# A change to a kernel

A Trainium2 kernel in raw Bass for eight cores. Each change is traced through the code before it is run; then its result is given, and at the end why.

## The reference

~~~python
import jax, jax.numpy as jnp
from jax import lax
import numpy as np
D_MODEL = 1024
BATCH = 8
SEQ = 2048
DEPTH = 4
CHUNK = 64
Q_BLOCK = 128
EPS = 1e-6
NEG_INF = -1e30
FOX_HEADS = 8
FOX_HEAD_DIM = 64
FOX_WIDTH = FOX_HEADS * FOX_HEAD_DIM
CONV_WIDTH = D_MODEL - FOX_WIDTH
CONV_TAPS = 3
FOX_GATE_BIAS_MEAN = 2.0
AB_IN_COLS = 3 * FOX_WIDTH + FOX_HEADS + 3 * CONV_WIDTH
HGRN_HEADS = 8
HGRN_HEAD_DIM = D_MODEL // HGRN_HEADS
HGRN_WIDTH = HGRN_HEADS * HGRN_HEAD_DIM
C_IN_COLS = 4 * HGRN_WIDTH
FFN_HIDDEN = -(-8 * D_MODEL // (3 * 256)) * 256
N_AB_LAYERS = (DEPTH + 1) // 2
N_C_LAYERS = DEPTH // 2
kernel_name = "hybrid_fox_shortconv_hgrn2_trunk"
def rms_norm(x, g):
    xf = x.astype(jnp.float32)
    y = xf * lax.rsqrt(jnp.mean(xf * xf, axis=-1, keepdims=True) + EPS)
    return (y * g.astype(jnp.float32)).astype(x.dtype)
def forgetting_attention(q, k, v, f_logit):
    S = q.shape[1]
    scale = FOX_HEAD_DIM ** -0.5
    c = jnp.cumsum(jax.nn.log_sigmoid(f_logit.astype(jnp.float32)), axis=1)
    c = jnp.transpose(c, (0, 2, 1))
    outs = []
    for blk in range(S // Q_BLOCK):
        q0 = blk * Q_BLOCK
        q1 = q0 + Q_BLOCK
        s = jnp.einsum('bqhd,bkhd->bhqk', q[:, q0:q1], k[:, :q1],
                       preferred_element_type=jnp.float32) * scale
        s = s + c[:, :, q0:q1, None] - c[:, :, None, :q1]
        mask = (q0 + jnp.arange(Q_BLOCK))[:, None] >= jnp.arange(q1)[None, :]
        s = jnp.where(mask, s, NEG_INF)
        p = jax.nn.softmax(s, axis=-1)
        outs.append(jnp.einsum('bhqk,bkhd->bqhd', p.astype(v.dtype), v[:, :q1]))
    return jnp.concatenate(outs, axis=1)
def short_gated_conv(u_b, u_c, u_x, conv_w):
    S = u_x.shape[1]
    z = u_c * u_x
    zp = jnp.pad(z, ((0, 0), (CONV_TAPS - 1, 0), (0, 0)))
    y = conv_w[0] * zp[:, 0:S]
    for j in range(1, CONV_TAPS):
        y = y + conv_w[j] * zp[:, j:j + S]
    return u_b * y
def hgrn2_chunkwise(q, k, v, log_f):
    Bn, S, H, Dk = q.shape
    Dv = v.shape[-1]
    n = S // CHUNK
    def to_chunks(a):
        return jnp.transpose(a.reshape(Bn, n, CHUNK, H, a.shape[-1]), (1, 0, 3, 2, 4))
    qc, kc, vc, gc = to_chunks(q), to_chunks(k), to_chunks(v), to_chunks(log_f)
    causal = jnp.tril(jnp.ones((CHUNK, CHUNK), dtype=bool))
    def step(state, inp):
        qi, ki, vi, gi = inp
        b = jnp.cumsum(gi, axis=2)
        o_inter = jnp.einsum('bhtd,bhde->bhte', qi * jnp.exp(b), state)
        rel = jnp.where(causal[:, :, None], b[:, :, :, None, :] - b[:, :, None, :, :], -jnp.inf)
        a = jnp.einsum('bhtd,bhsd,bhtsd->bhts', qi, ki, jnp.exp(rel))
        o = o_inter + jnp.einsum('bhts,bhse->bhte', a, vi)
        b_last = b[:, :, -1]
        k_dec = ki * jnp.exp(b_last[:, :, None, :] - b)
        state = jnp.exp(b_last)[..., None] * state + jnp.einsum('bhsd,bhse->bhde', k_dec, vi)
        return state, o
    s0 = jnp.zeros((Bn, H, Dk, Dv), jnp.float32)
    _, o = lax.scan(step, s0, (qc, kc, vc, gc))
    return jnp.transpose(o, (1, 0, 3, 2, 4)).reshape(Bn, S, H, Dv)
def fox_conv_layer(h, w_in, f_bias, conv_w, w_out):
    Bn, S, _ = h.shape
    proj = h @ w_in
    cuts = [FOX_WIDTH, 2 * FOX_WIDTH, 3 * FOX_WIDTH, 3 * FOX_WIDTH + FOX_HEADS,
            3 * FOX_WIDTH + FOX_HEADS + CONV_WIDTH, 3 * FOX_WIDTH + FOX_HEADS + 2 * CONV_WIDTH]
    q, k, v, f_logit, u_b, u_c, u_x = jnp.split(proj, cuts, axis=-1)
    heads = lambda a: a.reshape(Bn, S, FOX_HEADS, FOX_HEAD_DIM)
    a_out = forgetting_attention(heads(q), heads(k), heads(v), f_logit + f_bias)
    a_out = a_out.reshape(Bn, S, FOX_WIDTH).astype(h.dtype)
    b_out = short_gated_conv(u_b, u_c, u_x, conv_w).astype(h.dtype)
    return (jnp.concatenate([a_out, b_out], axis=-1) @ w_out).astype(h.dtype)
def hgrn2_layer(h, w_in, lower_bound, head_norm, w_out):
    Bn, S, _ = h.shape
    proj = (h @ w_in).astype(jnp.float32)
    q, f_logit, i_in, g_out = jnp.split(proj, 4, axis=-1)
    f = lower_bound + (1.0 - lower_bound) * jax.nn.sigmoid(f_logit)
    log_f = jnp.log(f)
    k = 1.0 - f
    heads = lambda a: a.reshape(Bn, S, HGRN_HEADS, HGRN_HEAD_DIM)
    o = hgrn2_chunkwise(heads(q), heads(k), heads(i_in), heads(log_f))
    o = o * lax.rsqrt(jnp.mean(o * o, axis=-1, keepdims=True) + EPS)
    o = o * head_norm.astype(jnp.float32).reshape(HGRN_HEADS, HGRN_HEAD_DIM)
    o = o.reshape(Bn, S, HGRN_WIDTH) * jax.nn.silu(g_out)
    return (o.astype(h.dtype) @ w_out).astype(h.dtype)
def swiglu(h, w_in, w_out):
    gate, up = jnp.split(h @ w_in, 2, axis=-1)
    return ((jax.nn.silu(gate) * up) @ w_out).astype(h.dtype)
def setup_inputs(seed: int = 0) -> dict:
    key = jax.random.key(seed)
    ks = jax.random.split(key, 14)
    f32 = jnp.float32
    def w(k, shape, fan_in):
        return jax.random.normal(k, shape, f32) * (fan_in ** -0.5)
    def gain(k, shape):
        return 1.0 + 0.02 * jax.random.normal(k, shape, f32)
    return {
        "x": jax.random.normal(ks[0], (BATCH, SEQ, D_MODEL), f32),
        "norm_mix": gain(ks[1], (DEPTH, D_MODEL)),
        "norm_ffn": gain(ks[2], (DEPTH, D_MODEL)),
        "final_norm": gain(ks[3], (D_MODEL,)),
        "ab_w_in": w(ks[4], (N_AB_LAYERS, D_MODEL, AB_IN_COLS), D_MODEL),
        "fox_f_bias": FOX_GATE_BIAS_MEAN + 0.5 * jax.random.normal(ks[5], (N_AB_LAYERS, FOX_HEADS), f32),
        "conv_w": w(ks[6], (N_AB_LAYERS, CONV_TAPS, CONV_WIDTH), CONV_TAPS),
        "ab_w_out": w(ks[7], (N_AB_LAYERS, D_MODEL, D_MODEL), D_MODEL),
        "c_w_in": w(ks[8], (N_C_LAYERS, D_MODEL, C_IN_COLS), D_MODEL),
        "c_lower_bounds": 0.5 * jax.random.normal(ks[9], (N_C_LAYERS, HGRN_WIDTH), f32),
        "c_head_norm": gain(ks[10], (N_C_LAYERS, HGRN_WIDTH)),
        "c_w_out": w(ks[11], (N_C_LAYERS, HGRN_WIDTH, D_MODEL), HGRN_WIDTH),
        "ffn_w_in": w(ks[12], (DEPTH, D_MODEL, 2 * FFN_HIDDEN), D_MODEL),
        "ffn_w_out": w(ks[13], (DEPTH, FFN_HIDDEN, D_MODEL), FFN_HIDDEN),
    }
def reference(x, norm_mix, norm_ffn, final_norm, ab_w_in, fox_f_bias, conv_w, ab_w_out,
              c_w_in, c_lower_bounds, c_head_norm, c_w_out, ffn_w_in, ffn_w_out):
    lb = jax.nn.softmax(c_lower_bounds.astype(jnp.float32), axis=0)
    lb = jnp.cumsum(lb, axis=0) - lb[0]
    for layer in range(DEPTH):
        h = rms_norm(x, norm_mix[layer])
        j = layer // 2
        if layer % 2 == 0:
            mix = fox_conv_layer(h, ab_w_in[j], fox_f_bias[j], conv_w[j], ab_w_out[j])
        else:
            mix = hgrn2_layer(h, c_w_in[j], lb[j], c_head_norm[j], c_w_out[j])
        x = x + mix.astype(x.dtype)
        h = rms_norm(x, norm_ffn[layer])
        x = x + swiglu(h, ffn_w_in[layer], ffn_w_out[layer]).astype(x.dtype)
    return rms_norm(x, final_norm)
~~~

## The kernel

This version passes the check below. Parts that the changes do not touch are left out, as marked.

~~~python
import contextlib
import numpy as np
import concourse.bass as bass
import concourse.mybir as mybir
from concourse.bass_utils import run_bass_kernel_spmd
F32 = mybir.dt.float32
BF16 = mybir.dt.bfloat16
AF = mybir.ActivationFunctionType
ALU = mybir.AluOpType
S = 2048
D = 1024
NKC = 8
# ... lines 13 to 36 left out
K_ONES = 128
# ... lines 38 to 61 left out
        self.res = list(res)
class Tracker:
# ... lines 64 to 70 left out
    def _wait(self, eng, reads, writes):
# ... lines 72 to 77 left out
        for so, v in deps.items():
            if so is eng and eng.skip_self:
                continue
            if eng.waited.get(so, 0) >= v:
# ... lines 82 to 84 left out
    def op(self, eng, fn, reads=(), writes=()):
        if self.plan:
            return
        self._wait(eng, reads, writes)
        inst = fn()
        eng.cnt += 1
        inst.then_inc(eng.sem, 1)
        for r in reads:
            r.readers[eng] = eng.cnt
        for w in writes:
            w.writers[eng] = eng.cnt
    def dma(self, q, so, fn, reads=(), writes=()):
# ... lines 97 to 99 left out
        inst = fn()
# ... lines 101 to 106 left out
def flat_res(*items):
    out = []
    for it in items:
        if isinstance(it, Res):
            out.append(it)
        elif isinstance(it, Buf):
            out.extend(it.res)
        else:
            for x in it:
                out.extend(flat_res(x))
    return out
def build(layers, final, n_ab, n_c, n_ffn, comps=("mix", "ffn")):
    nc = bass.Bass("TRN2", target_bir_lowering=False)
    es = contextlib.ExitStack()
    T = Tracker()
# ... lines 122 to 140 left out
    with es:
        def sb(name, shape, dt):
            return es.enter_context(nc.sbuf_tensor(name, list(shape), dt))
# ... lines 144 to 150 left out
        hmid = sb("hmid", [128, 16], F32)
        gsc = sb("gsc", [128, 2, 3, 16], F32)
        ps = es.enter_context(nc.psum_tensor("ps", [128, 8, 512], F32))
        psf = ps[:, :, :].rearrange("p b c -> p (b c)")
        PE = Eng(nc, es, "pe", nc.tensor, skip_self=True)
        ACT = Eng(nc, es, "act", nc.scalar)
        DVE = Eng(nc, es, "dve", nc.vector)
# ... lines 158 to 173 left out
        bank = [Res(f"bank{i}") for i in range(8)]
        ring_res = [Res(f"ring{i}") for i in range(RING_BYTES // GRAN)]
        small_res = Res("small")
        deriv_res = Res("deriv")
        cst_res = Res("cst")
        hmid_res = Res("hmid")
# ... lines 180 to 192 left out
        onesb = cst[:, K_ONES:K_ONES + 128]
# ... lines 194 to 198 left out
        class WStream:
# ... lines 200 to 220 left out
            def _pump(self):
                while self.i_issue < len(self.plan):
                    key, src, a, b = self.plan[self.i_issue]
# ... lines 224 to 233 left out
                    dst = ring[:, off // 2:off // 2 + a * b]
                    res = ring_res[off // GRAN:(off + nb) // GRAN]
                    k = i % RING_SEMS
                    T.dma(POOL, ring_sems[k], lambda: nc.gpsimd.dma_start(out=dst, in_=src),
# ... lines 238 to 241 left out
            def get(self, key, src, a, b):
                if T.plan:
                    self.plan.append((key, src, a, b))
                    bf = Buf(ring[:, 0:a * b].rearrange("p (a b) -> p a b", a=a), [ring_res[0]])
                    bf.widx = -1
                    return bf
                i = self.i_get
                self.i_get += 1
                assert self.plan[i][0] == key, (self.plan[i][0], key)
                if i not in self.slots:
                    self._pump()
                return self.slots.pop(i)
# ... lines 254 to 263 left out
        def proj_fm(w, c0, m, banks):
            for kc in range(NKC):
                def fn():
                    inst = None
                    for tt in range(4):
                        inst = nc.tensor.matmul(ps[0:m, banks[tt], :], lhsT=w.ap[:, kc, c0:c0 + m],
                                                rhs=hT[:, kc, tt * 512:(tt + 1) * 512],
                                                start=(kc == 0), stop=(kc == NKC - 1))
                    return inst
                T.op(PE, fn, reads=flat_res(w, h_res[kc]), writes=[bank[b] for b in banks])
        def proj_tile(w, c0, m, b, t):
            def fn():
                inst = None
                for kc in range(NKC):
                    inst = nc.tensor.matmul(ps[0:m, b, :], lhsT=w.ap[:, kc, c0:c0 + m],
                                            rhs=hT[:, kc, t * 512:(t + 1) * 512],
                                            start=(kc == 0), stop=(kc == NKC - 1))
                return inst
            T.op(PE, fn, reads=flat_res(w, ht_res[t]), writes=[bank[b]])
        class Norm:
# ... lines 284 to 295 left out
            def ss(self, t, c):
# ... lines 297 to 304 left out
                if c == NKC - 1:
                    rs = self.rs[t % 2]
# ... lines 307 to 311 left out
            def apply(self, n=NKC):
                while self.todo and n:
                    n -= 1
                    t, c = self.todo.pop(0)
                    sl = slice(t * 512, (t + 1) * 512)
                    rs = self.rs[t % 2]
                    fin = self.gcol == C_GFIN
                    dst = xT if fin else hT
# ... lines 320 to 325 left out
            def store(self, t, c=0, n=NKC):
                sl = slice(t * 512, (t + 1) * 512)
# ... lines 328 to 330 left out
        class Ready:
            def __init__(self):
                self.left = []
            def need(self, t):
                while self.left and self.left[0][0] <= t:
                    self.left.pop(0)[1]()
            def hint(self):
                if len(self.left) == 1:
                    self.left.pop(0)[1]()
        def first_norm(gcol):
# ... lines 341 to 346 left out
            rd = Ready()
            rd.left = [(t, lambda t=t: tile(t)) for t in range(4)]
            return rd
        class OutProj:
# ... lines 351 to 355 left out
            def step(self, banks):
# ... lines 357 to 360 left out
                cs = slice((dc % 2) * 128, (dc % 2) * 128 + 128)
                nk = self.nk
                parts = [(0, nk)] if dc else [(0, nk - 1), (nk - 1, nk)]
                for j0, j1 in parts:
                    rr = [self.rhs(j, t) for j in range(j0, j1)]
                    def fn():
                        inst = None
                        for j in range(j0, j1):
                            inst = nc.tensor.matmul(ps[:, b, :], lhsT=w.ap[:, j, cs], rhs=rr[j - j0].ap,
                                                    start=(j == 0), stop=(j == nk - 1))
                        return inst
                    T.op(PE, fn, reads=flat_res(w, rr), writes=[bank[b]])
                sl = slice(t * 512, (t + 1) * 512)
# ... lines 374 to 380 left out
            def run(self, banks):
                while self.i < 32:
                    self.step(banks)
                rd = Ready()
                def tail():
                    self.nm.apply()
                    self.nm.ss(3, 6)
                    self.nm.ss(3, 7)
                    self.nm.apply()
                rd.left = [(3, tail)]
                return rd
        def load_wout(units, src):
            out = []
            for dcp in range(4):
                bf = ubuf(units[dcp], 1, shape=("p (a b) -> p a b", dict(a=8)))
                dst = ubuf(units[dcp], 1)
                s_ = src(dcp)
                T.dma(POOL, sem_wo[dcp], lambda: nc.gpsimd.dma_start(out=dst.ap, in_=s_), writes=dst.res)
                out.append(bf)
            return out
        def ffn(gl, fi, rd, gnext):
# ... lines 402 to 405 left out
            for hc in range(NHC):
# ... lines 407 to 437 left out
                if hc == n0 - 1:
                    for dcp in range(4):
                        wo = W.get(("ffn_out", gl, dcp), ffn_out_d[fi, dcp][:, 0:n0 * 256], n0, 256)
                        for dcl in range(2):
                            dc = dcp * 2 + dcl
                            b0 = 4 * dcl
                            for j in range(n0):
                                a = ubuf(j, 1)
                                def fn():
                                    inst = None
                                    for tt in range(4):
                                        inst = nc.tensor.matmul(ps[:, b0 + tt, :], lhsT=wo.ap[:, j, dcl * 128:(dcl + 1) * 128],
                                                                rhs=a.ap[:, tt * 512:(tt + 1) * 512],
                                                                start=(j == 0), stop=(j == n0 - 1))
                                    return inst
# ... lines 453 to 459 left out
        def fox_layer(gl, ai, rd, gnext):
# ... lines 461 to 480 left out
            T.op(ACT, lambda: nc.scalar.activation(out=v4(F0.ap), in_=ps[0:8, 0:4, :], func=AF.Exp,
                                                   scale=-1.0, bias=nfb),
# ... lines 483 to 544 left out
            def pair_fillers(g):
# ... lines 546 to 548 left out
                for which, c0, dst in ((0, 0, qaug), (1, 128, kaug)):
                    for half in range(2):
                        for kc in range(NKC):
                            def fn(kc=kc, half=half, c0=c0):
                                def mm():
                                    inst = None
                                    for t2 in range(2):
                                        tt = half * 2 + t2
                                        inst = nc.tensor.matmul(ps[:, 5 + t2, :], lhsT=watt.ap[:, kc, c0:c0 + 128],
                                                                rhs=hT[:, kc, tt * 512:(tt + 1) * 512],
                                                                start=(kc == 0), stop=(kc == NKC - 1))
                                    return inst
                                T.op(PE, mm, reads=flat_res(watt, h_res[kc]), writes=bank[5:7])
                            fl.append(fn)
                        for hh in range(2):
                            def fe(hh=hh, half=half, which=which, dst=dst):
                                o = dst[s2 + hh].ap[0:64, half * 1024:(half + 1) * 1024].rearrange("p (a b) -> p a b", a=2)
                                i_ = ps[hh * 64:hh * 64 + 64, 5:7, :]
                                if which == 0:
                                    T.op(DVE, lambda: nc.vector.tensor_scalar(out=o, in0=i_, scalar1=0.125, scalar2=None,
                                                                              op0=ALU.mult),
                                         reads=bank[5:7], writes=dst[s2 + hh].res)
                                else:
                                    T.op(DVE, lambda: nc.vector.tensor_copy(out=o, in_=i_),
                                         reads=bank[5:7], writes=dst[s2 + hh].res)
                            fl.append(fe)
                for qd in range(4):
                    for t4 in range(4):
                        def fv(qd=qd, t4=t4):
# ... lines 578 to 586 left out
                            T.op(PE, mm, reads=flat_res(watt, h_res), writes=[bank[7]])
                        fl.append(fv)
                    for hh in range(2):
# ... lines 590 to 594 left out
                        fl.append(fve)
                for hh in range(2):
# ... lines 597 to 604 left out
                    fl.append(fr)
                fl.append(lambda: W.release(watt))
                return fl
            steps = []
            for qt in range(4):
                for j in range(4 * qt + 4):
                    r = j - 4 * qt
                    steps.append((qt, j, 128 * r if r > 0 else 0, r >= 0))
            for f in pair_fillers(0):
                f()
            for g in range(4):
# ... lines 616 to 618 left out
                for hh in range(2):
# ... lines 620 to 622 left out
                    def emit_s(si):
                        qt, j, off, diag = steps[si]
                        sbk = sbanks[si % 3]
                        def fn():
                            inst = nc.tensor.matmul(ps[:, sbk, off:512], lhsT=kaug[i].ap[0:70, j * 128:(j + 1) * 128],
                                                    rhs=qaug[i].ap[0:70, qt * 512 + off:(qt + 1) * 512],
                                                    start=True, stop=(not diag))
                            if diag:
                                inst = nc.tensor.matmul(ps[:, sbk, off:off + 128], lhsT=ident, rhs=maskneg,
                                                        start=False, stop=True)
                            return inst
                        T.op(PE, fn, reads=flat_res(kaug[i], qaug[i], cst_res), writes=[bank[sbk]])
                    def emit_norm(qt):
                        ob = 3 + qt % 2
                        T.op(ACT, lambda: nc.scalar.activation(out=rb.ap, in_=ps[64:128, ob, :], func=AF.Ln),
                             reads=[bank[ob]], writes=rb.res)
                        T.op(ACT, lambda: nc.scalar.activation(out=rb.ap, in_=rb.ap, func=AF.Exp, scale=-1.0),
                             reads=rb.res, writes=rb.res)
                        T.op(DVE, lambda: nc.vector.tensor_tensor(
                            out=aout[h // 2].ap[(h % 2) * 64:(h % 2) * 64 + 64, qt * 512:(qt + 1) * 512],
                            in0=ps[0:64, ob, :], in1=rb.ap, op=ALU.mult),
                            reads=flat_res(bank[ob], rb), writes=aout[h // 2].res)
                    emit_s(0)
                    emit_s(1)
                    for si, (qt, j, off, diag) in enumerate(steps):
# ... lines 648 to 651 left out
                        ob = 3 + qt % 2
                        T.op(ACT, lambda: nc.scalar.activation(out=pt.ap[:, off:512], in_=ps[:, sbk, off:512],
                                                               func=AF.Exp),
# ... lines 655 to 657 left out
                        T.op(PE, lambda: nc.tensor.matmul(ps[:, ob, off:512], lhsT=vaug[i].ap[:, j, :],
                                                          rhs=pt.ap[:, off:512], start=(j == 0), stop=(j == 4 * qt + 3)),
                             reads=flat_res(pt, vaug[i]), writes=[bank[ob]])
# ... lines 661 to 663 left out
                        if j == 4 * qt + 3:
                            deferred.append((2, qt))
                    for _, q in deferred:
                        emit_norm(q)
                for f in fillers:
                    f()
            rhs = lambda j, t: abuf((17 + j if j < 4 else 9 + j) * 4096 + t * 1024, 1024)
            op = OutProj(wout, 8, rhs, gnext, [6, 7], 8)
            return op.run([0, 1, 2, 3, 4, 5])
        def hgrn_layer(gl, ci, rd, gnext):
# ... lines 674 to 689 stand in the diff
            Wb = [abuf(W0 + i * 512, 512, F32) for i in range(4)]
            SB = [abuf(SB0 + i * 256, 256) for i in range(8)]
            b7bf = psf[:, 7 * 512:7 * 512 + 256].bitcast(BF16)
            pend = []
            nbank = [0]
            def pump(fl):
                if fl:
                    mm, evac = fl.pop(0)
                    b = nbank[0] % 3
                    nbank[0] += 1
                    mm(b)
                    pend.append((evac, b))
                    if len(pend) > 1:
                        e, eb = pend.pop(0)
                        e(eb)
            def flush():
                while pend:
                    e, eb = pend.pop(0)
                    e(eb)
            def proj_items(key, src, h, evac):
                w = W.get((key, gl, h), src, NKC, 128)
                fl = []
                for q in range(4):
                    def mm(b, q=q):
                        def fn():
                            inst = None
                            for kc in range(NKC):
                                inst = nc.tensor.matmul(ps[:, b, :], lhsT=w.ap[:, kc, :],
                                                        rhs=hT[:, kc, q * 512:(q + 1) * 512],
                                                        start=(kc == 0), stop=(kc == NKC - 1))
                            return inst
                        T.op(PE, fn, reads=flat_res(w, h_res), writes=[bank[b]])
                        if q == 3:
                            W.release(w)
                    fl.append((mm, lambda b, q=q: evac(b, q)))
                return fl
            def f_items(h):
                def evac(b, q):
                    dst = quarter(AB0, q, 1, F32)
                    T.op(ACT, lambda: nc.scalar.activation(out=dst.ap, in_=ps[:, b, :], func=AF.Sigmoid),
                         reads=[bank[b]], writes=dst.res)
                return proj_items("c_f", c_f_d[ci, h], h, evac)
            def g_items(h):
                def evac(b, q):
                    dst = G(h, q)
                    T.op(ACT, lambda: nc.scalar.activation(out=dst.ap, in_=ps[:, b, :], func=AF.Silu),
                         reads=[bank[b]], writes=dst.res)
                return proj_items("c_g", c_g_d[ci, h], h, evac)
            def q_items(h):
                noml = deriv[:, DV_NOML + gj * 8 + h:DV_NOML + gj * 8 + h + 1]
                def evac(b, q):
                    dst = QT(h, q)
                    e = quarter(BB0, q, 1, F32)
                    T.op(DVE, lambda: nc.vector.scalar_tensor_tensor(out=dst.ap, in0=ps[:, b, :], scalar=noml,
                                                                     in1=e.ap, op0=ALU.mult, op1=ALU.mult),
                         reads=flat_res(bank[b], e, deriv_res), writes=dst.res)
                return proj_items("c_q", c_q_d[ci, h], h, evac)
            def v_items(pair, part, parts):
                n = 8 // parts
                w = W.get(("c_v", gl, pair, part), c_v_d[ci, pair], NKC, 256)
                fl = []
                for i in range(n):
                    t2 = part * n + i
                    def mm(b, t2=t2, i=i):
                        def fn():
                            inst = None
                            for k in range(2):
                                o = ps[:, b, :].rearrange("p (a k e) -> p a k e", a=2, k=2)[:, :, k, :]
                                tt = 2 * t2 + k
                                for kc in range(NKC):
                                    inst = nc.tensor.matmul(o, lhsT=hT[:, kc, tt * 128:(tt + 1) * 128],
                                                            rhs=w.ap[:, kc, :].rearrange("p (a e) -> p a e", a=2),
                                                            start=(kc == 0), stop=(kc == NKC - 1))
                            return inst
                        T.op(PE, fn, reads=flat_res(w, h_res), writes=[bank[b]])
                        if i == n - 1:
                            W.release(w)
                    def evac(b, t2=t2):
                        o = Uf[:, 2 * pair * 2048:(2 * pair + 2) * 2048].rearrange("p (a x) -> p a x", a=2)[
                            :, :, t2 * 256:(t2 + 1) * 256]
                        res = [r for a in range(2) for r in abuf((2 * pair + a) * 4096 + t2 * 512, 512).res]
                        T.op(ACT, lambda: nc.scalar.copy(out=o, in_=ps[:, b, :].rearrange("p (a x) -> p a x", a=2)),
# ... lines 772 to 782 stand in the diff
                init = 0.0 if half == 0 else CB.ap[:, 1023:1024]
# ... lines 784 to 811 stand in the diff
                                                                 op0=ALU.add, op1=ALU.mult),
# ... lines 813 to 819 stand in the diff
                    in1=gsc[:, h % 2, 0, 4 * q:4 * q + n].rearrange("p (c o) -> p c o", o=1).broadcast_to([128, n, 128]),
# ... lines 821 to 827 stand in the diff
                    for i in range(n):
                        inst = nc.tensor.transpose(b7bf[:, i * 128:(i + 1) * 128], ke.ap[:, i * 128:(i + 1) * 128], ident)
                    return inst
                T.op(PE, fnt, reads=flat_res(ke, cst_res), writes=[bank[7]])
                def fna():
                    inst = None
                    for i in range(4):
                        c0 = i * 128
                        nc.tensor.matmul(ps[0:64, 5, c0:c0 + 128], lhsT=kt.ap[:, c0:c0 + 64],
                                         rhs=qt.ap[:, c0:c0 + 128], start=True, stop=True)
                        inst = nc.tensor.matmul(ps[64:128, 5, c0 + 64:c0 + 128], lhsT=kt.ap[:, c0 + 64:c0 + 128],
# ... lines 839 to 845 stand in the diff
                T.op(DVE, lambda: nc.vector.tensor_tensor(
                    out=v4(dm.ap), in0=v4(ps[:, 5, :]),
# ... lines 848 to 854 stand in the diff
                    for i in range(n):
                        inst = nc.tensor.matmul(ps[:, 6, i * 128:(i + 1) * 128], lhsT=kd.ap[:, i * 128:(i + 1) * 128],
                                                rhs=v.ap[:, i * 128:(i + 1) * 128], start=True, stop=True)
                    return inst
                T.op(PE, fn, reads=flat_res(kd, v), writes=[bank[6]])
                for i in range(n):
                    c = 4 * q + i
                    u = ps[:, 6, i * 128:(i + 1) * 128]
                    sn, sp = Wb[c % 4], Wb[(c - 1) % 4]
                    gr = gsc_res[h % 2]
                    if c == 0:
                        T.op(DVE, lambda: nc.vector.tensor_copy(out=sn.ap, in_=u), reads=[bank[6]], writes=sn.res)
                    else:
                        b12 = gsc[:, h % 2, 2, c - 1:c]
                        T.op(DVE, lambda: nc.vector.scalar_tensor_tensor(out=sn.ap, in0=sp.ap, scalar=b12, in1=u,
                                                                         op0=ALU.mult, op1=ALU.add),
                             reads=flat_res(sp, gr, bank[6]), writes=sn.res)
                    b1 = gsc[:, h % 2, 1, c:c + 1]
                    sbn = SB[(c + 1) % 8]
                    T.op(ACT, lambda: nc.scalar.activation(out=sbn.ap, in_=sn.ap, func=AF.Copy, scale=b1),
# ... lines 875 to 1027 stand in the diff
            T.dma(SP, sem_misc, lambda: nc.sync.dma_start(out=small[:, :], in_=small_d[:, :]), writes=[small_res])
            T.dma(POOL, sem_cst, lambda: nc.gpsimd.dma_start(out=cst[:, :], in_=const_d[:, :]), writes=[cst_res])
            for t in range(4):
                for k in range(2):
                    T.dma(SP, sem_xc[2 * t + k], lambda: nc.sync.dma_start(
                        out=xT[:, 4 * k:4 * k + 4, t * 512:(t + 1) * 512],
                        in_=xT_d[k * 512:(k + 1) * 512, t * 512:(t + 1) * 512].rearrange("(a p) s -> p a s", p=128)),
                        writes=[x_res[c][t] for c in range(4 * k, 4 * k + 4)])
            T.op(DVE, lambda: nc.vector.memset(deriv[:, :], 0.0), writes=[deriv_res])
            T.op(DVE, lambda: nc.vector.memset(deriv[:, NDERIV - 1:NDERIV], EPS), writes=[deriv_res])
            T.op(DVE, lambda: nc.vector.memset(deriv[:, NDERIV - 2:NDERIV - 1], 1.0), writes=[deriv_res])
            T.op(DVE, lambda: nc.vector.tensor_tensor(out=deriv[:, DV_LB + 8:DV_LB + 16], in0=small[:, C_CLB + 8:C_CLB + 16],
                                                      in1=small[:, C_CLB:C_CLB + 8], op=ALU.subtract),
                 reads=[small_res, deriv_res], writes=[deriv_res])
            T.op(ACT, lambda: nc.scalar.activation(out=deriv[:, DV_LB + 8:DV_LB + 16], in_=deriv[:, DV_LB + 8:DV_LB + 16],
                                                   func=AF.Sigmoid),
                 reads=[deriv_res], writes=[deriv_res])
            T.op(DVE, lambda: nc.vector.tensor_scalar(out=deriv[:, DV_OML:DV_OML + 16], in0=deriv[:, DV_LB:DV_LB + 16],
                                                      scalar1=-1.0, scalar2=1.0, op0=ALU.mult, op1=ALU.add),
                 reads=[deriv_res], writes=[deriv_res])
            T.op(DVE, lambda: nc.vector.tensor_scalar(out=deriv[:, DV_NOML:DV_NOML + 16], in0=deriv[:, DV_LB:DV_LB + 16],
                                                      scalar1=1.0, scalar2=-1.0, op0=ALU.mult, op1=ALU.add),
                 reads=[deriv_res], writes=[deriv_res])
            T.op(DVE, lambda: nc.vector.tensor_scalar(out=deriv[:, DV_NFB:DV_NFB + 2], in0=small[:, C_FBIAS:C_FBIAS + 2],
                                                      scalar1=-1.0, scalar2=None, op0=ALU.mult),
                 reads=[small_res, deriv_res], writes=[deriv_res])
        def body():
            stages = []
            for (gl, mi, fi) in layers:
                if "mix" in comps:
                    stages.append((hgrn_layer if gl % 2 else fox_layer, gl, mi, C_GMIX + gl * 8))
                if "ffn" in comps:
                    stages.append((ffn, gl, fi, C_GFFN + gl * 8))
            gnext = [s[3] for s in stages[1:]] + [C_GFIN if final else None]
            rd = first_norm(stages[0][3])
            for (fn, gl, i, _), gn in zip(stages, gnext):
                rd = fn(gl, i, rd, gn)
            rd.need(3)
            if not T.plan:
                nc.sync.wait_ge(sem_out.sem, sem_out.cnt)
        T.plan = True
        body()
        T.plan = False
# ... lines 1071 to 1074 left out
def _consts():
# ... lines 1076 to 1083 left out
    c[:, K_SCAN:K_SCAN + 1024] = np.broadcast_to((tt % 128) != 64, (128, 1024))
# ... lines 1085 to 1122 left out
def run_layers(xT_list, inp, wts, layer_ids, final, comps=("mix", "ffn")):
# ... lines 1124 to 1128 left out
    for i, l in enumerate(layer_ids):
        if l % 2 == 0:
            layers.append((l, ia, i)); ia += 1
# ... lines 1132 to 1148 left out
    res = run_bass_kernel_spmd(nc, in_maps, core_ids=list(range(NCORES)))
# ... lines 1150 to 1157 left out
~~~

## The check

Each version is built for the chip and then run in the instruction-level simulator with its race detector on. The run must end, and the outputs must be finite and agree with the reference within bounds. A version can fail by a data race, a semaphore race, a deadlock, NaN or inf, wrong values, a read of memory that it has not written, or a refusal by the build. The simulator fills memory that was never written with NaN and refuses most reads of bytes that still belong to an earlier tile. The race detector takes semaphore waits and drains, with what follows from them, as order. Queue order serves between TensorE's matmuls and transposes, except in the row-tile case below; on another engine it does not order a compute instruction's write after an earlier compute instruction's read, whatever the distance. It also counts as data races, when nothing orders them, two engines on one PSUM bank and 32-partition quadrant, reads included; two matmuls from different row tiles of one tiling mode into one bank and quadrant; and two Pool instructions in which different Q7 cores both read or both write the same 16 partitions, the cores being counted from each operand's start partition. A wait on an engine's compute instruction covers its earlier compute instructions. Most reads of SBUF or PSUM bytes last written under another tensor's name are refused, padding included.

## Change 1, to the kernel above

~~~diff
--- before.py
+++ after.py
@@ -674,16 +674,16 @@
             gj = gl // 2
             KB = 1024
             VO0, AB0, BB0, CB0 = 0, 32 * KB, 40 * KB, 48 * KB
-            QT0, KT0, G0 = 56 * KB, 62 * KB, 66 * KB
-            KD0, DM0, W0, SB0 = 72 * KB, 74 * KB, 76 * KB, 78 * KB
-            O20, RS0, KE0 = 80 * KB, 82 * KB, 86 * KB
+            QT0, KT0, G0 = 56 * KB, 61 * KB, 65 * KB
+            KD0, O20, DM0, W0, SB0 = 72 * KB, 73 * KB, 74 * KB, 76 * KB, 78 * KB
+            RS0, OG0, KE0 = 80 * KB, 82 * KB, 86 * KB
             def quarter(base, q, n=1, dt=BF16):
                 sz = 1024 if dt == BF16 else 2048
                 return abuf(base + q * sz, n * sz, dt)
             AB, BB, CB = [abuf(o, 8 * KB, F32) for o in (AB0, BB0, CB0)]
             CB3 = CB.ap.rearrange("p (c t) -> p c t", t=128)
-            QT = lambda h, q: quarter(QT0, (4 * h + q) % 6)
-            G = lambda h, q: quarter(G0, (4 * h + q) % 6)
+            QT = lambda h, q: quarter(QT0, (4 * h + q) % 5)
+            G = lambda h, q: quarter(G0, (4 * h + q) % 7)
             KT = lambda q: quarter(KT0, q)
             VO = lambda h, q: quarter(VO0 + h * 4096, q)
             OT = [ubuf(h, 1) for h in range(8)]
@@ -772,11 +772,12 @@
                              reads=[bank[b]], writes=res)
                     fl.append((mm, evac))
                 return fl
-            def prep_ln(h):
+            def prep_ln(h, half):
                 lb = deriv[:, DV_LB + gj * 8 + h:DV_LB + gj * 8 + h + 1]
                 oml = deriv[:, DV_OML + gj * 8 + h:DV_OML + gj * 8 + h + 1]
-                T.op(ACT, lambda: nc.scalar.activation(out=BB.ap, in_=AB.ap, func=AF.Ln, scale=oml, bias=lb),
-                     reads=flat_res(AB, deriv_res), writes=BB.res)
+                src, dst = quarter(AB0, 2 * half, 2, F32), quarter(BB0, 2 * half, 2, F32)
+                T.op(ACT, lambda: nc.scalar.activation(out=dst.ap, in_=src.ap, func=AF.Ln, scale=oml, bias=lb),
+                     reads=flat_res(src, deriv_res), writes=dst.res)
             def prep_scan(half):
                 src = quarter(BB0, 2 * half, 2, F32)
                 dst = quarter(CB0, 2 * half, 2, F32)
@@ -784,28 +785,33 @@
                 T.op(DVE, lambda: nc.vector.tensor_tensor_scan(out=dst.ap, data0=scanmask, data1=src.ap, initial=init,
                                                                op0=ALU.mult, op1=ALU.add),
                      reads=flat_res(src, cst_res, [] if half == 0 else quarter(CB0, 1, 1, F32)), writes=dst.res)
-            def prep_mid(h):
+            def prep_mid(h, half):
                 hx = gsc[:, h % 2, :, :]
-                T.op(DVE, lambda: nc.vector.tensor_copy(out=hmid[:, :], in_=CB3[:, :, 63]), reads=CB.res,
+                cb = quarter(CB0, 2 * half, 2, F32)
+                cs = slice(8 * half, 8 * half + 8)
+                T.op(DVE, lambda: nc.vector.tensor_copy(out=hmid[:, cs], in_=CB3[:, cs, 63]), reads=cb.res,
                      writes=[hmid_res])
-                T.op(DVE, lambda: nc.vector.tensor_copy(out=hx[:, 0, :], in_=CB3[:, :, 127]), reads=CB.res,
+                T.op(DVE, lambda: nc.vector.tensor_copy(out=hx[:, 0, cs], in_=CB3[:, cs, 127]), reads=cb.res,
                      writes=[gsc_res[h % 2]])
+                T.op(DVE, lambda: nc.vector.tensor_tensor(
+                    out=CB3[:, cs, 0:64], in0=CB3[:, cs, 0:64],
+                    in1=hmid[:, cs].rearrange("p (c o) -> p c o", o=1).broadcast_to([128, 8, 64]), op=ALU.subtract),
+                    reads=flat_res(cb, hmid_res), writes=cb.res)
+            def prep_gsc(h):
+                hx = gsc[:, h % 2, :, :]
                 T.op(DVE, lambda: nc.vector.tensor_tensor(out=hx[:, 1, 0:15], in0=hmid[:, 1:16], in1=hx[:, 0, 0:15],
                                                           op=ALU.subtract),
                      reads=[hmid_res, gsc_res[h % 2]], writes=[gsc_res[h % 2]])
-                T.op(DVE, lambda: nc.vector.tensor_tensor(
-                    out=CB3[:, :, 0:64], in0=CB3[:, :, 0:64],
-                    in1=hmid[:, :].rearrange("p (c o) -> p c o", o=1).broadcast_to([128, 16, 64]), op=ALU.subtract),
-                    reads=flat_res(CB, hmid_res), writes=CB.res)
                 T.op(DVE, lambda: nc.vector.tensor_tensor(out=hx[:, 2, 0:15], in0=hx[:, 0, 1:16], in1=hx[:, 1, 0:15],
                                                           op=ALU.add),
                      reads=[gsc_res[h % 2]], writes=[gsc_res[h % 2]])
                 T.op(ACT, lambda: nc.scalar.activation(out=hx[:, :, 0:15], in_=hx[:, :, 0:15], func=AF.Exp),
                      reads=[gsc_res[h % 2]], writes=[gsc_res[h % 2]])
-            def prep_exp():
-                T.op(ACT, lambda: nc.scalar.activation(out=BB.ap, in_=CB.ap, func=AF.Exp), reads=CB.res, writes=BB.res)
-                T.op(ACT, lambda: nc.scalar.activation(out=CB.ap, in_=CB.ap, func=AF.Exp, scale=-1.0),
-                     reads=CB.res, writes=CB.res)
+            def prep_exp(half):
+                src, dst = quarter(CB0, 2 * half, 2, F32), quarter(BB0, 2 * half, 2, F32)
+                T.op(ACT, lambda: nc.scalar.activation(out=dst.ap, in_=src.ap, func=AF.Exp), reads=src.res, writes=dst.res)
+                T.op(ACT, lambda: nc.scalar.activation(out=src.ap, in_=src.ap, func=AF.Exp, scale=-1.0),
+                     reads=src.res, writes=src.res)
             def prep_k(q):
                 a, e, dst = quarter(AB0, q, 1, F32), quarter(CB0, q, 1, F32), KT(q)
                 T.op(DVE, lambda: nc.vector.scalar_tensor_tensor(out=dst.ap, in0=a.ap, scalar=-1.0, in1=e.ap,
@@ -813,7 +819,7 @@
                      reads=flat_res(a, e), writes=dst.res)
             def b_ke(h, q):
                 n = 4 if q < 3 else 3
-                kt, ke = KT(q), quarter(KE0, q % 2)
+                kt, ke = KT(q), quarter(KE0, 0)
                 T.op(DVE, lambda: nc.vector.tensor_tensor(
                     out=ke.ap[:, 0:n * 128].rearrange("p (a c) -> p a c", a=n),
                     in0=kt.ap[:, 0:n * 128].rearrange("p (a c) -> p a c", a=n),
@@ -821,7 +827,7 @@
                     op=ALU.mult),
                     reads=flat_res(kt, gsc_res[h % 2]), writes=ke.res)
             def b_ta(h, q):
-                kt, qt, ke = KT(q), QT(h, q), quarter(KE0, q % 2)
+                kt, qt, ke = KT(q), QT(h, q), quarter(KE0, 0)
                 n = 4 if q < 3 else 3
                 def fnt():
                     inst = None
@@ -839,7 +845,7 @@
                                                 rhs=qt.ap[:, c0 + 64:c0 + 128], start=True, stop=True)
                     return inst
                 T.op(PE, fna, reads=flat_res(kt, qt), writes=[bank[5]])
-                kd = quarter(KD0, q % 2)
+                kd = quarter(KD0, 0)
                 dm = quarter(DM0, q % 2)
                 T.op(DVE, lambda: nc.vector.tensor_copy(out=kd.ap[:, 0:n * 128], in_=b7bf[:, 0:n * 128]),
                      reads=[bank[7]], writes=kd.res)
@@ -848,7 +854,7 @@
                     in1=cmask.rearrange("p (o c) -> p o c", o=1).broadcast_to([128, 4, 128]), op=ALU.mult),
                     reads=flat_res(bank[5], cst_res), writes=dm.res)
             def b_u(h, q):
-                kd, v = quarter(KD0, q % 2), VO(h, q)
+                kd, v = quarter(KD0, 0), VO(h, q)
                 n = 4 if q < 3 else 3
                 def fn():
                     inst = None
@@ -875,153 +881,107 @@
                          reads=flat_res(sn, gr), writes=sbn.res)
             def b_pvi(h, q):
                 dm, v, qt = quarter(DM0, q % 2), VO(h, q), QT(h, q)
-                ob = 3 + q % 2
                 for i in range(4):
                     c = 4 * q + i
                     sl = slice(i * 128, (i + 1) * 128)
                     def fn():
-                        inst = nc.tensor.matmul(ps[:, ob, sl], lhsT=v.ap[:, sl], rhs=dm.ap[:, sl],
+                        inst = nc.tensor.matmul(ps[:, 3, sl], lhsT=v.ap[:, sl], rhs=dm.ap[:, sl],
                                                 start=True, stop=(c == 0))
                         if c > 0:
-                            inst = nc.tensor.matmul(ps[:, ob, sl], lhsT=SB[c % 8].ap, rhs=qt.ap[:, sl],
+                            inst = nc.tensor.matmul(ps[:, 3, sl], lhsT=SB[c % 8].ap, rhs=qt.ap[:, sl],
                                                     start=False, stop=True)
                         return inst
-                    T.op(PE, fn, reads=flat_res(dm, v, qt, SB[c % 8] if c > 0 else []), writes=[bank[ob]])
-                o2 = quarter(O20, q % 2)
-                T.op(ACT, lambda: nc.scalar.activation(out=o2.ap, in_=ps[:, ob, :], func=AF.Square),
-                     reads=[bank[ob]], writes=o2.res)
+                    T.op(PE, fn, reads=flat_res(dm, v, qt, SB[c % 8] if c > 0 else []), writes=[bank[3]])
+                o2, og, g = quarter(O20, 0), quarter(OG0, q % 2, 1, F32), G(h, q)
+                T.op(ACT, lambda: nc.scalar.activation(out=o2.ap, in_=ps[:, 3, :], func=AF.Square),
+                     reads=[bank[3]], writes=o2.res)
+                T.op(DVE, lambda: nc.vector.tensor_tensor(out=og.ap, in0=ps[:, 3, :], in1=g.ap, op=ALU.mult),
+                     reads=flat_res(bank[3], g, o2), writes=og.res)
             def b_ss(h, q):
-                o2 = quarter(O20, q % 2)
-                T.op(PE, lambda: nc.tensor.matmul(ps[:, 7, :], lhsT=onesb, rhs=o2.ap, start=True, stop=True),
-                     reads=flat_res(o2, cst_res), writes=[bank[7]])
+                o2 = quarter(O20, 0)
+                T.op(PE, lambda: nc.tensor.matmul(ps[:, 4, :], lhsT=onesb, rhs=o2.ap, start=True, stop=True),
+                     reads=flat_res(o2, cst_res), writes=[bank[4]])
             def b_norm(h, q):
                 hn = small[:, C_HNORM + gj * 8 + h:C_HNORM + gj * 8 + h + 1]
-                rs, g, ot = quarter(RS0, q % 2, 1, F32), G(h, q), VO(h, q)
-                tb = rs
-                ob = 3 + q % 2
-                T.op(ACT, lambda: nc.scalar.activation(out=rs.ap, in_=ps[:, 7, :], func=AF.Ln, scale=1.0 / 128,
+                rs, og, ot = quarter(RS0, 0, 1, F32), quarter(OG0, q % 2, 1, F32), VO(h, q)
+                T.op(ACT, lambda: nc.scalar.activation(out=rs.ap, in_=ps[:, 4, :], func=AF.Ln, scale=1.0 / 128,
                                                        bias=eps_ap),
-                     reads=flat_res(bank[7], deriv_res), writes=rs.res)
+                     reads=flat_res(bank[4], deriv_res), writes=rs.res)
                 T.op(ACT, lambda: nc.scalar.activation(out=rs.ap, in_=rs.ap, func=AF.Exp, scale=-0.5),
                      reads=rs.res, writes=rs.res)
-                T.op(DVE, lambda: nc.vector.scalar_tensor_tensor(out=tb.ap, in0=ps[:, ob, :], scalar=hn, in1=rs.ap,
+                T.op(DVE, lambda: nc.vector.scalar_tensor_tensor(out=ot.ap, in0=og.ap, scalar=hn, in1=rs.ap,
                                                                  op0=ALU.mult, op1=ALU.mult),
-                     reads=flat_res(bank[ob], rs, small_res), writes=tb.res)
-                T.op(DVE, lambda: nc.vector.tensor_tensor(out=ot.ap, in0=tb.ap, in1=g.ap, op=ALU.mult),
-                     reads=flat_res(tb, g), writes=ot.res)
-            def fill(fl):
+                     reads=flat_res(og, rs, small_res), writes=ot.res)
+            T.op(DVE, lambda: nc.vector.memset(ps[64:128, 5, :], 0.0), writes=[bank[5]])
+            at = {}
+            def put(P, fn, *args):
+                at.setdefault(P, []).append((fn, args))
+            for n in range(8):
+                P0 = 16 * n
+                d = 4 if n == 0 else 0
+                if n > 1:
+                    put(P0 + 8, b_norm, n - 2, 3)
+                put(P0 + 8 - d, prep_ln, n, 0)
+                put(P0 + 8 - d, prep_ln, n, 1)
+                put(P0 + 9 - d, prep_scan, 0)
+                put(P0 + 10 - d, prep_scan, 1)
+                put(P0 + 10 - d, prep_mid, n, 0)
+                put(P0 + 11 - d, prep_exp, 0)
+                put(P0 + 12 - d, prep_mid, n, 1)
+                put(P0 + 12 - d, prep_exp, 1)
+                put(P0 + 13 - d, prep_gsc, n)
+                for q in range(4):
+                    put(P0 + 13 + q, prep_k, q)
+            for n in range(8):
+                P0 = 16 * n
+                for q in range(4):
+                    put(P0 + 16 + 4 * q, b_ke, n, q)
+                    put(P0 + 17 + 4 * q, b_ta, n, q)
+                    put(P0 + 19 + 4 * q, b_u, n, q)
+                    put(P0 + 22 + 4 * q, b_pvi, n, q)
+                    late = 1 if q == 0 and n > 0 else 0
+                    put(P0 + 24 + 4 * q + late, b_ss, n, q)
+                    if q < 3 or n > 5:
+                        put(P0 + 24 + 4 * q + late, b_norm, n, q)
+            def slot(P, fl):
                 if fl:
                     pump(fl)
-                elif op is not None:
-                    op.step([0, 1])
+                for fn, args in at.get(P, []):
+                    fn(*args)
+            f, g, v = f_items(0), g_items(0), v_items(0, 0, 1)
+            for k, fl in enumerate((f, f, f, g, g, g, f, g)):
+                if k < 3:
+                    rd.need(k)
+                if k == 6:
+                    rd.need(3)
+                slot(k - 4, fl)
+                if k == 0:
+                    rd.hint()
+            for k in range(8):
+                slot(4 + k, v)
+            fl = q_items(0)
+            for k in range(4):
+                slot(12 + k, fl)
+            for n in range(1, 8):
+                for k, src in enumerate((f_items, g_items, None, q_items)):
+                    if src is not None:
+                        fl = src(n)
+                    elif n < 7:
+                        fl = v_items((n + 1) // 2, (n + 1) % 2, 2)
+                    else:
+                        fl = []
+                    for i in range(4):
+                        slot(16 * n + 4 * k + i, fl)
+            flush()
             op = None
-            T.op(DVE, lambda: nc.vector.memset(ps[64:128, 5, :], 0.0), writes=[bank[5]])
-            fl = f_items(0)
-            fv = v_items(0, 0, 1)
-            rd.need(0)
-            pump(fl)
-            rd.hint()
-            rd.need(1)
-            pump(fl)
-            rd.need(2)
-            pump(fl)
-            for _ in range(4):
-                pump(fv)
-            rd.need(3)
-            pump(fl)
-            pump(fv)
-            prep_ln(0)
-            prep_scan(0)
-            prep_scan(1)
-            prep_mid(0)
-            for _ in range(3):
-                pump(fv)
-            prep_exp()
-            fl = q_items(0) + g_items(0)
-            for i in range(8):
-                pump(fl)
-                if i < 4:
-                    prep_k(i)
-            for h in range(8):
-                nxt = h + 1 if h < 7 else None
-                fl = f_items(nxt) if nxt else []
-                if not nxt:
+            for P in range(128, 149):
+                if P == 129:
                     op = OutProj(load_wout([8, 9, 10, 11], lambda dcp: c_out_d[ci, dcp]), 8,
                                  lambda j, t: VO(j, t), gnext, [2], 12)
-                if h > 0:
-                    b_pvi(h - 1, 3)
-                b_ke(h, 0)
-                b_ta(h, 0)
-                b_ke(h, 1)
-                pump(fl)
-                pump(fl)
-                b_u(h, 0)
-                pump(fl)
-                pump(fl)
-                b_pvi(h, 0)
-                if h < 6:
-                    fl = v_items(1 + h // 2, h % 2, 2)
-                if h > 0:
-                    b_ss(h - 1, 3)
-                pump(fl)
-                if h == 6 or h == 7:
-                    flush()
-                if nxt:
-                    prep_ln(nxt)
-                    prep_scan(0)
-                if h > 0:
-                    b_norm(h - 1, 3)
-                b_ta(h, 1)
-                b_ke(h, 2)
-                b_ss(h, 0)
-                pump(fl)
-                b_norm(h, 0)
-                b_u(h, 1)
-                if nxt:
-                    prep_scan(1)
-                fill(fl)
-                if nxt:
-                    prep_mid(nxt)
-                fill(fl)
-                if nxt:
-                    flush()
-                    prep_exp()
-                    fl = q_items(nxt)
-                b_pvi(h, 1)
-                fill(fl)
-                b_ta(h, 2)
-                b_ke(h, 3)
-                b_ss(h, 1)
-                fill(fl)
-                b_u(h, 2)
-                if nxt:
-                    prep_k(0)
-                b_norm(h, 1)
-                fill(fl)
-                if nxt:
-                    prep_k(1)
-                fill(fl)
-                b_pvi(h, 2)
-                if nxt:
-                    fl = g_items(nxt)
-                b_ta(h, 3)
-                if nxt:
-                    prep_k(2)
-                b_ss(h, 2)
-                b_norm(h, 2)
-                fill(fl)
-                b_u(h, 3)
-                if nxt:
-                    prep_k(3)
-                fill(fl)
-                fill(fl)
-                fill(fl)
-                if not nxt:
-                    b_pvi(h, 3)
-                    b_ss(h, 3)
-                    b_norm(h, 3)
-            flush()
-            return op.run([0, 1, 3, 4, 5, 6])
+                if P > 136:
+                    op.step([0, 1])
+                slot(P, [])
+            return op.run([0, 1, 5, 6, 7])
         eps_ap = deriv[:, NDERIV - 1:NDERIV]
         one_ap = deriv[:, NDERIV - 2:NDERIV - 1]
         def setup():
~~~

### Trace

**Step 1. Hunks in order.**
- Layout: QT0 at 56K, 5 slots; KT0 61K; G0 65K, 7 slots; KD0 and O20 1K each; DM0, W0, SB0 stay; RS0 is one 2K slot; OG0 is new, two 2K fp32 slots; KE0 is one slot.
- `prep_ln`, `prep_mid` and `prep_exp` are split by half; `prep_gsc` holds the rest of mid.
- `b_ke`, `b_ta`, `b_u`: single `ke` and `kd`.
- `b_pvi`: bank 3 only, and it writes `og = o*g`. `b_ss` moves to bank 4. `b_norm` reads `og` and bank 4.
- The hand-written order becomes table `at`, driven by `slot(P, fl)`. OutProj steps run for P > 136, and the final `run` uses banks 0, 1, 5, 6, 7.

**Step 2. Layout.** QT 56–61K, KT 61–65K, G 65–72K, KD 72–73K, O2 73–74K, DM 74–76K, W 76–78K, SB 78–80K, RS 80–82K, OG 82–86K, KE 86–87K. Nothing overlaps, and the old end was 88K. The space closes.

**Step 3. Does the AB/BB/CB chain for head n hold?** `slot` pumps first and then runs the table, and an evacuation happens one pump later. `f_items(n)` evacuates AB quarters in slots 16n+1 to 16n+4. `prep_k(n-1,3)` reads AB at 16(n-1)+16 = 16n, before that. ln is at 16n+8, scan 0 at +9, scan 1 at +10, exp 0 at +11, exp 1 at +12. Scan 1 needs column 1023 of CB; it is put at +10 ahead of `prep_mid(n,0)`, which alters only columns 0:64 of each chunk, and ahead of exp 0. The q evacuations read BB in slots +13 to +16, after both exps. Head 0 is four slots earlier: f quarter 3 is multiplied in slot 2 and evacuated in slot 3, and ln is at 4. In order.

**Step 4. gsc and hmid.** `prep_mid` fills 8 columns per half, at +10 and +12. `prep_gsc` at +13 reads columns 1:16 of hmid and 0:16 of hx, all filled by then. `b_ke(n,0)` at +16 sees the exponentiated values. Parity buffer n%2 was last used by head n-2 at 16n-1. Values are unchanged from the joined form.

**Step 5. Is QT with 5 slots overwritten early?** QT(h+1,q) is written at 16h+29+q and displaces index 4h+q-1, which is QT(h,q-1). For q=1 that is QT(h,0), read last at 22, written at 30. For q=2, 26 against 31. For q=3, 30 against 32. For q=0 it displaces QT(h-1,3), read at 16h+18. Each old reader is emitted first.

**Step 6. G with 7 slots.** G(h+1,q) is evacuated at 16h+21+q and displaces index 4h+q-3. q=3 displaces G(h,0), read by `b_pvi` at 22, written at 24. q=0, 1, 2 displace G(h-1,1..3), read by 16h+18. For head 7 the last g item stays pending until slot 124, well before `b_pvi(7,3)` at 146, with its bank untouched. This holds too.

**Step 7. Single buffers.** ke: written 16+4q, read 17+4q. kd: written 17+4q, read 19+4q, rewritten 21+4q. o2: written 22+4q, read at 24+4q or 25, rewritten 26+4q. KT(n+1,3) is written at 16n+32, after `b_ta(n,3)` at 16n+29. SB: `b_pvi(q)` at 22+4q precedes `b_u(q+1)` at 23+4q, and across heads 16n+34 precedes 16n+35. No stale read appears.

**Step 8. og and bank 4 across heads.** `b_ss(n,3)` is at 16n+36 and its norm, for n≤5, at 16(n+2)+8 = 16n+40. The next user of bank 4 is `b_ss(n+1,0)` at 16n+41. og slot 1 is written at 16n+34, read at 16n+40 and rewritten at 16n+42. In order.

**Step 9. Banks and operand rules.** In `b_pvi` both Square on ACT and the multiply on DVE read bank 3. The multiply lists `o2` as a read, so it waits for Square. The Trainium skill's PSUM page makes two engines on one bank and quadrant a collision, reads included; `reads=flat_res(bank[3], g, o2)` closes that. The multiply has one PSUM and one SBUF input, and fp32 `og` goes to SBUF, so it is legal. Projections use banks 0–2, transposes 7, products 5 and 6.

**Step 10. Weights and V.** v parts: n=1 loads (1,0), n=2 (1,1), up to n=6 (3,1). Head 2's `b_u` is at 51, and its last V evacuation is at 44. Head 0 now holds f, g and v weights at once; ring size and `_pump` rules are left out, so their fit is not shown. Both passes run the same `get` order.

**Step 11. The tail: does each OutProj step follow the norm it reads?** The loop body at P is `if P > 136: op.step([0, 1])` and then `slot(P, [])`. Head 7 has P0 = 112. `late = 1 if q == 0 and n > 0` gives 1 for q=0, so `b_norm` is put at 112+24+0+1 = 137. q=1 gives 112+24+4 = 140, q=2 gives 144, q=3 gives 148.

At P=137, `op.step` is therefore emitted before `b_norm(7,0)`. The first step has dc=0 and splits its parts into (0,7) and (7,8); the second reads `self.rhs(7, t)`, which is VO(7,t). Lines 357–360, where t and dc are derived, are left out. The tail, which finishes tile 3 with chunks 6 and 7, indicates t outer and dc inner; step 0 is t=0, dc=0 under either nesting.

**Step 12. What does VO(7,0) hold then?** V was evacuated there by `v_items(3, 1, 2)` and its partner, and `b_norm` overwrites it in place: `ot = VO(h, q)`. At P=137 the bytes are still V. The tracker makes the PE wait for the writer recorded so far, the V evacuation; the later norm write waits for this matmul as a reader. Thus no race, no NaN and no refusal: the bytes are written, finite and under the same buffer. The old code reached its first `fill` with `op` set only after `b_norm(h, 0)`, so the passing order had the dependence.

**Step 13. Size of the error.** Output features 0–127 for tokens 0–511 get head 7's raw V·W in place of the gated, normalised output. V has about unit variance, and 128 of 1024 contraction rows are wrong, so the error is roughly 0.4 per element in x, in layers 1 and 3 on every core, and it spreads through later layers. bf16 rounding is far smaller.

**Step 14. Other steps in the tail.** P=138 to 144 are t=0 after the norm; 145 to 148 are t=1, after the norm at 140. The `run` after 148 follows the norm of q=3. The wout load at 129 covers units 8–11, 32–48K, whose last q evacuation came with `flush()`. Only step 0 is wrong.

**Step 15. Weighing.** Buffer reuse, banks and operands close. The one certain fault, on every schedule, is the emission order at P=137, which gives finite wrong numbers. The unseen ring fit is a lesser doubt. The forecast is wrong values.

Verdict before the run: it gives wrong values (chance of passing: 5 in 100).

### Result

The version gave wrong values.

~~~text
output 0 (8, 2048, 1024): relative error 8.374e-02 (under 2e-2 is asked for); farthest at (0, 221, 47): -0.5496582388877869 for 1.0588963031768799
~~~

## Trying a fix

Step 11 found this fault. At P=137, `op.step([0, 1])` is emitted before `b_norm(7,0)`. The reported error, 8.374e-02, has its farthest point at token 221, feature 47, inside step 13's block of tokens 0–511 and features 0–127. The first step must follow that norm.

~~~diff
--- before.py
+++ after.py
@@ -979,5 +979,5 @@
                     op = OutProj(load_wout([8, 9, 10, 11], lambda dcp: c_out_d[ci, dcp]), 8,
                                  lambda j, t: VO(j, t), gnext, [2], 12)
-                if P > 136:
+                if P > 137:
                     op.step([0, 1])
                 slot(P, [])
~~~

The first output step moves to P=138, after the norm at 137. Eleven steps remain in the loop instead of twelve; `run` continues from `self.i` up to 32. Tile 1 likely starts at 146, after its norm at 140, and tiles 2 and 3 follow the loop. No buffer or bank is added. The residual risk is a second numerical fault hidden by this one or an unseen dependence on the step count; both look small. Chance of passing: 93 in 100.

The patched version passed the check.

The patched version passed the check; it was not run on a chip. The patch cures the fault: the first output step at P=138 now follows `b_norm(7,0)` at 137. It writes no wait by hand: with the norm emitted first, the tracker makes the matmul that reads VO(7,0) wait for it. It gives up one in-loop step, the one at 137, so eleven run in the loop and 21 are left to `run`. That tile 1 starts at 146 rests on left-out lines, as the forecast's "likely" says. The printed code shows no other place to mend.

## Why change 1 failed

The deciding rule comes from the code: `Tracker.op` takes its order from emission, so a reader emitted before an in-place writer waits only for the older data, and the writer then waits for that reader. Before the change, `fill` first met a set `op` after `b_norm(h, 0)`, which protected these lines. A chip would be harmed too (not run), because the semaphores enforce the wrong order.

The trace in hindsight. The forecast of wrong values was right. Step 11 decided it, and step 12 gave the finite stale V. One detail in step 12 is false: "V was evacuated there by `v_items(3, 1, 2)` and its partner". Each part has n = 4, so part 1 covers t2 = 4 to 7, which is quarters 2 and 3; quarter 0 comes from `v_items(3, 0, 2)` alone, t2 = 0 and 1. The consequence is the same. Step 11's t and dc rested on left-out lines, and step 13's 0.4 was an estimate. The patched run settles step 10's ring doubt, since it shares that `get` order and passed.

To carry over. When hand-ordered emission becomes a slot table under a tracker that takes order from emission, compare the slot of each in-place producer with its first consumer, including which of the two goes first within one slot.
